# A change to a kernel

A Trainium2 kernel in Tile for eight cores. Each change is traced through the code before it is run; then its result is given, and at the end why.

## The inputs

From the reference program:

~~~python
D_MODEL = 2048
BATCH = 1
SEQ = 256
DEPTH = 1
CHUNK = 64
Q_BLOCK = 128
EPS = 1e-6
DN_HEADS = 8
DN_DK = 128
DN_DV = 128
CONV_K = 4
FOX_HEADS = 8
FOX_DH = 128
DN_QK = DN_HEADS * DN_DK
DN_V = DN_HEADS * DN_DV
FOX_W = FOX_HEADS * FOX_DH
MIX_WIDTH = DN_V + FOX_W
CONV_CH = 2 * DN_QK + DN_V
IN_SIZES = (DN_QK, DN_QK, DN_V, DN_V, DN_HEADS, DN_HEADS, FOX_W, FOX_W, FOX_W, FOX_HEADS)
IN_WIDTH = 2 * DN_QK + 2 * DN_V + 2 * DN_HEADS + 3 * FOX_W + FOX_HEADS
N_GROUPS = 4
EXPERTS_PER_GROUP = 8
TOP_K = 2
D_EXPERT = 512
kernel_name = 'hybrid_deltanet_fox_hmoe_block'
_drawn_inputs = setup_float32
def setup_float32(seed: int = 0) -> dict:
    key = jax.random.key(0)
    ks = jax.random.split(key, 24)
    f32 = jnp.float32
    L, D = DEPTH, D_MODEL
    nrm = lambda k_, shape, fan: jax.random.normal(k_, shape, f32) * (fan ** -0.5)
    dt = jax.random.uniform(ks[8], (L, DN_HEADS), f32, 0.001, 0.1)
    return {
        'x': jax.random.normal(ks[0], (BATCH, SEQ, D), f32),
        'c': jax.random.normal(ks[1], (BATCH, D), f32),
        'w_ada': nrm(ks[2], (L, D, 6 * D), D),
        'b_ada': 0.01 * jax.random.normal(ks[3], (L, 6 * D), f32),
        'norm1_g': 1.0 + 0.01 * jax.random.normal(ks[4], (L, D), f32),
        'w_in': nrm(ks[5], (L, D, IN_WIDTH), D),
        'conv_w': nrm(ks[6], (L, CONV_K, CONV_CH), CONV_K),
        'a_log': jnp.log(jax.random.uniform(ks[7], (L, DN_HEADS), f32, 1.0, 16.0)),
        'dt_bias': dt + jnp.log(-jnp.expm1(-dt)),
        'dn_onorm_g': 1.0 + 0.01 * jax.random.normal(ks[9], (L, DN_DV), f32),
        'fox_f_bias': jax.random.uniform(ks[10], (L, FOX_HEADS), f32, 1.0, 3.0),
        'w_out': nrm(ks[11], (L, MIX_WIDTH, D), MIX_WIDTH),
        'norm2_g': 1.0 + 0.01 * jax.random.normal(ks[12], (L, D), f32),
        'w_router_group': nrm(ks[13], (L, D, N_GROUPS), D),
        'b_router_group': 0.01 * jax.random.normal(ks[14], (L, N_GROUPS), f32),
        'w_router_expert': nrm(ks[15], (L, D, N_GROUPS * EXPERTS_PER_GROUP), D),
        'b_router_expert': 0.01 * jax.random.normal(ks[16], (L, N_GROUPS * EXPERTS_PER_GROUP), f32),
        'w1': nrm(ks[17], (L, N_GROUPS, EXPERTS_PER_GROUP, D, D_EXPERT), D),
        'w3': nrm(ks[18], (L, N_GROUPS, EXPERTS_PER_GROUP, D, D_EXPERT), D),
        'w2': nrm(ks[19], (L, N_GROUPS, EXPERTS_PER_GROUP, D_EXPERT, D), D_EXPERT),
        'final_g': 1.0 + 0.01 * jax.random.normal(ks[20], (D,), f32),
    }
def setup_float32(seed=0):
    import zlib
    import numpy as np
    out = dict(_drawn_inputs(seed))
    spreads = {}
    factors = {'norm1_g': 3.947,
     'dn_onorm_g': 2.68,
     'norm2_g': 3.351,
     'b_router_group': 32.671,
     'b_router_expert': 3.198,
     'final_g': 32.804}
    for name, (base, spread) in spreads.items():
        noise = np.random.default_rng([zlib.crc32(name.encode()), seed]).standard_normal(out[name].shape)
        drawn = base * np.exp(spread * noise) if base else spread * noise
        out[name] = __import__('jax').numpy.asarray(drawn.astype(out[name].dtype))
    for name, factor in factors.items():
        out[name] = (out[name] * factor).astype(out[name].dtype)
    return out
def setup_inputs():
    return {k: jnp.asarray(v).astype(jnp.bfloat16) for k, v in setup_float32(0).items()}
~~~

## The kernel

This version passes the check below. Parts that the changes do not touch are left out, as marked.

~~~python
import numpy as np
import ml_dtypes
import concourse.bass as bass
import concourse.tile as tile
from concourse import mybir
F32 = mybir.dt.float32
BF = mybir.dt.bfloat16
I32 = mybir.dt.int32
AF = mybir.ActivationFunctionType
OP = mybir.AluOpType
AX = mybir.AxisListType
GROUPS = [list(range(8))]
ALL = ("core_a", "core_b", "hbm")
D = 2048
EPS = 1e-6
NEG = -1e30
DEPTH = 2
SHIFT = 0
def input_shard_spec():
    return {
        "w_out": (None, None, ALL),
        "w1": (None, ("core_a", "core_b"), "hbm", None, None),
        "w3": (None, ("core_a", "core_b"), "hbm", None, None),
        "w2": (None, ("core_a", "core_b"), "hbm", None, None),
        "a_log": (None, ALL),
        "dt_bias": (None, ALL),
        "fox_f_bias": (None, ALL),
    }
def _consts():
    p = np.arange(128)[:, None]
    f = np.arange(128)[None, :]
# ... lines 32 to 44 left out
    cb = [ident, neg_strict, neg_incl, low_incl_neg] + lvls + [tri_strict, np.ones((128, 128)), iota1]
    cb = np.concatenate([c.astype(np.float32) for c in cb], axis=1)
# ... lines 47 to 49 left out
    cf = np.concatenate([c.astype(np.float32) for c in [ident, tri_incl, np.ones((128, 128)), sel]], axis=1)
    return cb.astype(ml_dtypes.bfloat16), cf
def kernel(tc, ins, outs):
    nc = tc.nc
    v, s, g, pe, sy = nc.vector, nc.scalar, nc.gpsimd, nc.tensor, nc.sync
    def mm(out, l, r, start=True, stop=True, **kw):
        return pe.matmul(out, lhsT=l, rhs=r, start=start, stop=stop, **kw)
    cbn, cfn = _consts()
    cb_d = nc.inline_tensor(cbn, name="cb_const")
    cf_d = nc.inline_tensor(cfn, name="cf_const")
    x_in = ins["x"]
    pid = sy.partition_id()
# ... lines 62 to 67 left out
    def slot(i, name, n=8192):
        return sp_.tile([128, n], BF, name=name, tag=f"s{i}", bufs=1)
    cb = per.tile([128, cbn.shape[1]], BF, name="cb")
    cf = per.tile([128, cfn.shape[1]], F32, name="cf")
    ident_b = cb[:, 0:128]
# ... lines 73 to 77 left out
    ones_b = cb[:, 1536:1664]
    iota1 = cb[:, 1664:1728]
    ident = cf[:, 0:128]
    tri = cf[:, 128:256]
    ones = cf[:, 256:384]
    sel = cf[0:16, 384:392]
    mh = per.tile([128, 2], F32, name="mh")
    g.memset(mh[:], -0.5)
    MH = lambda ap_: mh[:, 0:ap_.shape[1]]
    att = ExitStack()
    ap = att.enter_context(tc.sbuf_pool(name="ap", bufs=1))
    a2 = att.enter_context(tc.sbuf_pool(name="a2", bufs=1))
    wo = a2.tile([128, 16, 256], BF, name="wo")
    oall = [a2.tile([128, 8, 512], BF, name=f"oall{a}") for a in range(2)]
    chain = []
    def bulk(out, in_, eng=None):
        i = (eng or sy).dma_start(out=out, in_=in_)
        if len(chain) >= DEPTH:
            tc.add_manual_dep(i.ins, chain[-DEPTH].ins.name,
                              mybir.DependencyInfo(mybir.DependencyClass.Sync, mybir.DependencyReason.DATA), reason="queue depth")
        if chain:
            tc.add_manual_dep(i.ins, chain[-1].ins.name,
                              mybir.DependencyInfo(mybir.DependencyClass.NoSync, mybir.DependencyReason.DATA), reason="queue order")
        chain.append(i)
        return i
    def after(i, j):
        tc.add_manual_dep(i.ins, j.ins.name,
                          mybir.DependencyInfo(mybir.DependencyClass.NoSync, mybir.DependencyReason.DATA), reason="order")
    def ldc(name, src, shape, eng=g, dt=BF, pool=per):
        tl = pool.tile(shape, dt, name=name)
        eng.dma_start(out=tl[:], in_=src)
        return tl
    cT = per.tile([128, 16], BF, name="cT")
    sy.dma_start(out=cT[:], in_=ins["c"][0, :].rearrange("(p k) -> p k", k=16))
    bada = per.tile([1, 6, 256], BF, name="bada")
# ... lines 113 to 115 left out
    cw = ap.tile([128, 3, 4], BF, name="cw")
# ... lines 117 to 119 left out
    al = ap.tile([128, 3], BF, name="al")
# ... lines 121 to 123 left out
    xsl = a2.tile([128, 2, 256], BF, name="xsl")
    g.dma_start(out=xsl[:], in_=x_in[0, :, bass.ds(pid_g * 256, 256)].rearrange("(t p) d -> p t d", p=128))
    n2s = per.tile([128, 2], BF, name="n2s")
    g.dma_start(out=n2s[:], in_=ins["norm2_g"][0, bass.ds(pid_g * 256, 256)].rearrange("(k p) -> p k", p=128), allow_slow_non_contiguous=True)
    fgr = per.tile([1, 256], BF, name="fgr")
    g.dma_start(out=fgr[:], in_=ins["final_g"][bass.ds(pid_g * 256, 256)].rearrange("(o n) -> o n", o=1))
    wr = per.tile([128, 2, 36], BF, name="wr")
    g.dma_start(out=wr[:, :, 0:4], in_=ins["w_router_group"][0, bass.ds(pid_g * 256, 256), :].rearrange("(k p) n -> p k n", p=128))
    g.dma_start(out=wr[:, :, 4:36], in_=ins["w_router_expert"][0, bass.ds(pid_g * 256, 256), :].rearrange("(k p) n -> p k n", p=128))
    br = per.tile([1, 36], BF, name="br")
    s.dma_start(out=br[:, 0:4], in_=ins["b_router_group"][:, :])
    s.dma_start(out=br[:, 4:36], in_=ins["b_router_expert"][:, :])
    s.dma_start(out=cb[:], in_=cb_d[:, :])
    s.dma_start(out=cf[:], in_=cf_d[:, :])
    xs_ = slot(6, "xs")
    x_sb = xs_[:, 0:4096].rearrange("p (t d) -> p t d", t=2)
    xT = xs_[:, 4096:8192].rearrange("p (k t) -> p k t", k=16)
    wada = ins["w_ada"][0].rearrange("(p k) n -> p k n", k=16)
    PARTS = (0, 1, 3, 4, 2, 5)
    wa = []
    def load_ada(gi, sl):
        tl = slot(sl, f"wa{gi}")[:].rearrange("p (j k n) -> p j k n", j=2, k=16)
        for j in range(2):
            c0 = PARTS[2 * gi + j]
            bulk(tl[:, j], wada[:, :, bass.ds(pid * 256 + c0 * D, 256)])
        wa.append(tl)
    load_ada(0, 0)
    bulk(x_sb, x_in[0].rearrange("(t p) d -> p t d", p=128))
    load_ada(1, 4)
    winX = slot(1, "winX", 16 * 515)[:].rearrange("p (k n) -> p k n", k=16)
    winY = slot(2, "winY")[:, 0:16 * 384].rearrange("p (k n) -> p k n", k=16)
    wi = ins["w_in"][0].rearrange("(k p) n -> p k n", p=128)
    WC = {}
    for nm, w_, o_, c0 in (("k", winX, 0, 1024), ("vb", winX, 384, 6160), ("q", winX, 128, 0), ("v", winX, 256, 2048),
                           ("qb", winY, 128, 4112), ("kb", winY, 256, 5136), ("z", winY, 0, 3072)):
        WC[nm] = w_[:, :, o_:o_ + 128]
        bulk(WC[nm], wi[:, :, bass.ds(pid * 128 + c0, 128)])
        if nm == "vb":
            for i, c1 in enumerate((4096, 4104, 7184)):
                sy.dma_start(out=winX[:, :, 512 + i:513 + i], in_=wi[:, :, bass.ds(pid + c1, 1)], allow_slow_non_contiguous=True)
    wvg = winX[:, :, 384:515]
    load_ada(2, 5)
    bulk(wo[:], ins["w_out"][0].rearrange("(k p) n -> p k n", p=128))
    W = {}
    def load_w(n, e, tl, dma):
        if n == "w2":
            tv = tl[:].rearrange("p (k n) -> p k n", k=4)
            src = ins[n][0, 0, e].rearrange("(k p) n -> p k n", p=128)
            h = 2
        else:
            tv = tl[:].rearrange("p (k n) -> p k n", k=16)
            src = ins[n][0, 0, e].rearrange("(k p) n -> p k n", p=128)
            h = 8
        for i in range(2):
            dma(tv[:, i * h:(i + 1) * h], src[:, i * h:(i + 1) * h])
        W[n, e] = tv
    wz = per.tile([128, 128], BF, name="wz")
    v.memset(wz[:], 0.0)
    ps = ExitStack()
    pp = ps.enter_context(tc.psum_pool(name="pp", bufs=1))
    def PS(name, shape, tag, bufs=None, dt=F32):
        return pp.tile(shape, dt, name=name, tag=tag, bufs=bufs)
    A = lambda name, shape, dt=F32: PS(name, shape, "A", 3, dt)
    B = lambda name, shape, dt=F32: PS(name, shape, "B", 3, dt)
    C = lambda name, shape, dt=F32: PS(name, shape, "C", 2, dt)
    def warm(n, name, l=None, x=None, pool=None):
        pt = C("warm" + name, [128, 512])
        for _ in range(n):
            mm(pt[:], wz[:, 0:128] if l is None else l, wz[:].unsqueeze(1).to_broadcast([128, 4, 128]) if x is None else x)
    warm(16, "a")
    sc = per.tile([128, 16], F32, name="sc")
    s.activation(sc[:], cT[:], AF.Silu)
    chl = per.tile([128, 16, 2], BF, name="chl")
    v.tensor_copy(chl[:, :, 0], sc[:])
    v.tensor_tensor(chl[:, :, 1], sc[:], chl[:, :, 0], OP.subtract)
    e0 = per.tile([1, 2], BF, name="e0")
    v.memset(e0[:, 0:1], 1.0)
    v.memset(e0[:, 1:2], 0.0)
    def modrows(gi, name):
        pt = A("pm" + name, [2, 2, 256])
        rt = ap.tile([2, 512], F32, name="rows" + name, tag="rows", bufs=2)
        for j in range(2):
            for k in range(16):
                mm(pt[:, j, :], chl[:, k, :], wa[gi][:, j, k, :], start=(k == 0), stop=False, skip_group_check=True)
            mm(pt[:, j, :], e0[:], bada[:, PARTS[2 * gi + j], :], start=False, stop=True, skip_group_check=True)
            v.tensor_copy(rt[:, j * 256:(j + 1) * 256], pt[:, j, :])
        return rt
    def allgather(dst, src, pat):
        with tc.collective(replica_groups=GROUPS, shared_outs=[dst], sems=1) as cc:
            (recv,) = cc.sems
            inc = cc.remote_dma_broadcast_einops(dst, src, remote_sem=recv, repeat=pat)
            cc.wait_inc(recv, inc, acquire=[dst])
    rowsA = modrows(0, "A")
    rall = ap.tile([16, 512], F32, name="rall", tag="rall")
    allgather(rall[:], rowsA[:], "R p c -> S (R p) c")
    pn = B("pn", [128, 2, 16], BF)
    pe.transpose(pn[:, 0, :], n1r[:], ident_b[0:16, 0:16])
    pe.transpose(pn[:, 1, :], n2r[:], ident_b[0:16, 0:16])
    n12 = per.tile([128, 2, 16], F32, name="n12")
    v.tensor_copy(n12[:], pn[:])
    for kq in range(4):
        pt = B(f"xtp{kq}", [128, 4, 256], BF)
        for kk in range(4):
            k = 4 * kq + kk
            for t in range(2):
                pe.transpose(pt[:, kk, t * 128:(t + 1) * 128], x_sb[:, t, k * 128:(k + 1) * 128], ident_b)
        (v.tensor_copy if kq % 2 else s.copy)(xT[:, 4 * kq:4 * kq + 4, :], pt[:])
    ssx = per.tile([128, 2], F32, name="ssx")
    hhl = slot(3, "hhl", 16 * 514)[:].rearrange("p (k n) -> p k n", k=16)
    for t in range(2):
        junk = hhl[:, 8 * t:8 * t + 8, 0:256]
        s.activation(junk, x_sb[:, t, :].rearrange("p (a b) -> p a b", a=8), AF.Square, accum_out=ssx[:, t:t + 1])
    rx = per.tile([128, 2], F32, name="rx")
    v.tensor_scalar(rx[:], ssx[:], 1.0 / D, EPS, OP.mult, OP.add)
    g.tensor_tensor(rx[:], rx[:], MH(rx[:]), OP.pow)
    alf = per.tile([128, 3], F32, name="alf")
    cwf = per.tile([128, 3, 4], F32, name="cwf")
    def rep(col, name, eng, tag=None, bufs=None):
        t_ = ap.tile([128, 128], F32, name=name, tag=tag or name, bufs=bufs or 1)
        eng.tensor_scalar(t_[:], ones, col, None, OP.mult)
        return t_
    def cols(rall_, name):
        pt = A("pc" + name, [128, 4, 8])
        for q in range(4):
            mm(pt[:, q, :], rall_[:, q * 128:(q + 1) * 128], sel)
        return pt[:].rearrange("p (j h) r -> p j r h", h=2)
    k2 = lambda tl: tl.rearrange("p (r h) -> p r h", h=2)
    warm(12, "b")
    pcA = cols(rall, "A")
    s1 = per.tile([128, 16], F32, name="s1")
    i_s1 = v.scalar_tensor_tensor(k2(s1[:]), pcA[:, 1], 1.0, k2(n12[:, 0, :]), OP.add, OP.mult)
    for k in range(16):
        s.activation(hhl[:, k, 0:256], xT[:, k, :], AF.Copy, scale=s1[:, k:k + 1])
        v.scalar_tensor_tensor(hhl[:, k, 256:512], xT[:, k, :], s1[:, k:k + 1], hhl[:, k, 0:256], OP.mult, OP.subtract)
        if k == 0:
            shv = hhl[:, :, 512].rearrange("p (r h) -> p r h", h=2)
            v.tensor_copy(shv, pcA[:, 0])
            v.tensor_tensor(hhl[:, :, 513].rearrange("p (r h) -> p r h", h=2), pcA[:, 0], shv, OP.subtract)
    prr = B("prr", [128, 256])
    for t in range(2):
        mm(prr[:, t * 128:(t + 1) * 128], rep(rx[:, t:t + 1], f"rrx{t}", v, "rp", 3)[:], ident)
    Rr = ap.tile([128, 256], F32, name="Rr")
    v.tensor_copy(Rr[:], prr[:])
    def projT(name, pool):
        pt = pool("pj" + name, [128, 258])
        w = WC[name]
        for k in range(16):
            mm(pt[:], w[:, k], hhl[:, k, 256:514], start=(k == 0), stop=False, skip_group_check=True)
            mm(pt[:, 0:256], w[:, k], hhl[:, k, 0:256], start=False, stop=(k == 15), skip_group_check=True)
        cc_ = ap.tile([128, 1], F32, name="cc" + name)
        v.tensor_reduce(cc_[:], pt[:, 256:258], AX.X, OP.add)
        return pt, cc_
    after(v.tensor_copy(alf[:], al[:]), i_s1)
    after(v.tensor_copy(cwf[:], cw[:]), i_s1)
    qkv = ap.tile([128, 3, 256], F32, name="qkv")
    CI = {"q": 0, "k": 1, "v": 2}
    def conv(nm):
        i = CI[nm]
        pt, cc_ = projT(nm, A)
        pad = ap.tile([128, 259], F32, name=f"pad{i}", tag="pad", bufs=2)
        v.memset(pad[:, 0:3], 0.0)
        v.tensor_tensor(pad[:, 3:259], pt[:, 0:256], Rr[:], OP.mult)
        s.activation(pad[:, 3:259], pad[:, 3:259], AF.Identity, bias=cc_[:])
        y = ap.tile([128, 256], F32, name=f"cy{i}", tag="cy", bufs=2)
        v.tensor_scalar(y[:], pad[:, 0:256], cwf[:, i, 0:1], None, OP.mult)
        for j in range(1, 4):
            v.scalar_tensor_tensor(y[:], pad[:, j:j + 256], cwf[:, i, j:j + 1], y[:], OP.mult, OP.add)
        s.activation(qkv[:, i, :], y[:], AF.Silu)
    conv("k")
    rowsB = modrows(1, "B")
    gates = ap.tile([128, 2, 3], F32, name="gates")
    vb = ap.tile([128, 2, 128], F32, name="vb")
    pvt = [A(f"pjv{t}", [128, 131]) for t in range(2)]
    pcv = C("pcv", [2, 131])
    for k in range(16):
        mm(pcv[:], hhl[:, k, 512:514], wvg[:, k], k == 0, k == 15)
        for t in range(2):
            for hl in range(2):
                mm(pvt[t][:], hhl[:, k, hl * 256 + t * 128:hl * 256 + (t + 1) * 128], wvg[:, k], start=(k == 0 and hl == 0), stop=(k == 15 and hl == 1))
    cvr = ap.tile([2, 131], F32, name="cvr")
    s.copy(cvr[:], pcv[:])
    pcb_ = C("pcbv", [128, 131])
    mm(pcb_[:], ones[0:2, :], cvr[:])
    cvb = ap.tile([128, 131], F32, name="cvb")
# ... lines 308 to 310 left out
    gx = ap.tile([128, 2, 3], F32, name="gx")
# ... lines 312 to 315 left out
    gab = ap.tile([128, 2, 3], F32, name="gab")
# ... lines 317 to 319 left out
    sp = ap.tile([128, 2, 3], F32, name="sp")
    v.scalar_tensor_tensor(sp[:], gx[:], 0.0, gab[:], OP.max, OP.add)
    nea = ap.tile([128, 1], F32, name="nea")
    s.activation(nea[:], alf[:, 0:1], AF.Exp)
    gsp = ap.tile([128, 4], F32, name="gsp")
# ... lines 325 to 328 left out
    ktok = ap.tile([128, 2, 128], F32, name="ktok")
    vtok = ap.tile([128, 2, 128], F32, name="vtok")
    def tokmaj(i, dst):
        pt = B(f"ktp{i}", [128, 2, 128])
        for t in range(2):
            pe.transpose(pt[:, t, :], qkv[:, i, t * 128:(t + 1) * 128], ident)
        s.copy(dst[:], pt[:])
# ... lines 336 to 338 left out
    gcl = ap.tile([128, 2, 4], F32, name="gcl")
    v.tensor_copy(gcl[:], pgc[:])
    gc, glast = gcl[:, 0, 0:2], gcl[:, 1, 0:2]
    fcol = ap.tile([128, 2], F32, name="fcol")
    v.tensor_copy(fcol[:, 0:1], gcl[:, 0, 2:3])
    v.tensor_tensor(fcol[:, 1:2], gcl[:, 0, 3:4], gcl[:, 1, 2:3], OP.add)
    epst = ap.tile([128, 1], F32, name="epst")
    v.memset(epst[:], EPS)
    def lognorm(i, nm):
        sq = ap.tile([128, 256], F32, name="sq" + nm, tag="sq")
        s.activation(sq[:], qkv[:, i, :], AF.Square)
        pss = B("pss" + nm, [128, 2])
        for t in range(2):
            mm(pss[:, t:t + 1], sq[:, t * 128:(t + 1) * 128], ones[:, 0:1])
        ll = ap.tile([128, 2], F32, name="ll" + nm)
        s.activation(ll[:], pss[:], AF.Ln, bias=epst[:])
        v.tensor_scalar(ll[:], ll[:], -0.5, None, OP.mult)
        return ll
    lk = lognorm(1, "k")
    cols_t = ap.tile([128, 5, 2], F32, name="cols_t")
# ... lines 359 to 361 left out
    E = [ap.tile([128, 2, 128], F32, name=f"E{t}") for t in range(2)]
    MQ = [ap.tile([128, 2, 128], F32, name=f"MQ{t}") for t in range(2)]
    def decay(t, h, col, neg, i):
        rr_ = rep(cols_t[:, col, t:t + 1], f"rc{t}{h}", v, "rp", 3)
        pe_ = B(f"pE{t}{h}", [128, 128])
        mm(pe_[:], rr_[:], ident, True, False)
        mm(pe_[:], ident_b, neg, False, True)
        s.activation(E[t][:, h, :], pe_[:], AF.Exp, bias=cols_t[:, 0, t:t + 1])
        pk = B(f"pK{t}{h}", [128, 128])
        ts = slice(t * 128, (t + 1) * 128)
        mm(pk[:], qkv[:, 1, ts], qkv[:, i, ts])
        v.tensor_tensor(MQ[t][:, h, :], pk[:], E[t][:, h, :], OP.mult)
    for t in range(2):
        decay(t, 0, 2, neg_strict, 1)
    T = [None, None]
    U = [None, None]
    X = [None, None]
    def msk_(i, t):
        m_ = ap.tile([128, 128], F32, name=f"Ms{i}{t}", tag=f"Ms{t}", bufs=3)
        (g if i > 1 else v).tensor_tensor(m_[:], MQ[t][:, 0, :], lvl[i], OP.mult)
        return m_
    for t in range(2):
        U[t] = ap.tile([128, 128], F32, name=f"U{t}")
        T[t] = ap.tile([128, 128], F32, name=f"T{t}")
        X[t] = ap.tile([128, 128], F32, name=f"X{t}")
# ... lines 387 to 410 left out
    ecol = ap.tile([128, 4, 2], F32, name="ecol")
# ... lines 412 to 414 left out
    rallB = ap.tile([16, 512], F32, name="rallB", tag="rall")
    allgather(rallB[:], rowsB[:], "R p c -> S (R p) c")
    pz, ccz = projT("z", A)
    zg = ap.tile([128, 256], F32, name="zg")
    v.tensor_tensor(zg[:], pz[:, 0:256], Rr[:], OP.mult)
    s.activation(zg[:], zg[:], AF.Silu, bias=ccz[:])
    dngf = ap.tile([128, 1], F32, name="dngf")
    v.tensor_copy(dngf[:], dng[:])
    v.tensor_scalar(zg[:], zg[:], dngf[:], None, OP.mult)
    vbt = ap.tile([128, 2, 128], F32, name="vbt", tag="vbt")
    for t in range(2):
        v.tensor_scalar(vbt[:, t, :], vtok[:, t, :], ecol[:, 2, t:t + 1], None, OP.mult)
    kd0 = ap.tile([128, 128], F32, name="kd0")
    v.tensor_scalar(kd0[:], ktok[:, 0, :], ecol[:, 0, 0:1], None, OP.mult)
    wk1 = ap.tile([128, 128], F32, name="wk1")
# ... lines 430 to 432 left out
    u0 = ap.tile([128, 128], F32, name="u0")
# ... lines 434 to 436 left out
    w1T = ap.tile([128, 128], F32, name="w1T")
# ... lines 438 to 440 left out
    S1 = ap.tile([128, 128], F32, name="S1")
# ... lines 442 to 445 left out
    vn1 = ap.tile([128, 128], F32, name="vn1")
# ... lines 447 to 449 left out
    oq = ap.tile([128, 128], F32, name="oq")
    v.tensor_scalar(oq[:], pqs[:], ecol[:, 3, 1:2], None, OP.mult)
    po = C("po", [128, 2, 128])
    mm(po[:, 0, :], MQ[0][:, 1, :], u0[:])
    mm(po[:, 1, :], MQ[1][:, 1, :], vn1[:])
    oa = ap.tile([128, 2, 128], F32, name="oa", tag="vbt")
    v.tensor_copy(oa[:, 0, :], po[:, 0, :])
    v.tensor_tensor(oa[:, 1, :], oq[:], po[:, 1, :], OP.add)
    so = ap.tile([128, 2], F32, name="so")
    jo = ap.tile([128, 128], BF, name="jo")
    for t in range(2):
        s.activation(jo[:], oa[:, t, :], AF.Square, accum_out=so[:, t:t + 1])
    ro = ap.tile([128, 2], F32, name="ro")
    v.tensor_scalar(ro[:], so[:], 1.0 / 128, EPS, OP.mult, OP.add)
    g.tensor_tensor(ro[:], ro[:], MH(ro[:]), OP.pow)
    osend = [a2.tile([128, 2, 256], BF, name=f"osend{a}") for a in range(2)]
    of = ap.tile([128, 2, 256], F32, name="of")
    pot = B("pot", [128, 256])
    for t in range(2):
        v.tensor_scalar(oa[:, t, :], oa[:, t, :], ro[:, t:t + 1], None, OP.mult)
        pe.transpose(pot[:, t * 128:(t + 1) * 128], oa[:, t, :], ident)
    v.tensor_tensor(of[:, 0, :], pot[:], zg[:], OP.mult)
    def hilo(a):
        v.tensor_copy(osend[a][:, 0, :], of[:, a, :])
        v.tensor_tensor(osend[a][:, 1, :], of[:, a, :], osend[a][:, 0, :], OP.subtract)
    hilo(0)
    pq, ccq = projT("qb", A)
    qb = ap.tile([128, 256], F32, name="qb")
    v.tensor_tensor(qb[:], pq[:, 0:256], Rr[:], OP.mult)
    v.tensor_scalar(qb[:], qb[:], ccq[:], float(128.0 ** -0.5), OP.add, OP.mult)
    pkb, cck = projT("kb", A)
    kb = ap.tile([128, 256], F32, name="kb")
    v.tensor_tensor(kb[:], pkb[:, 0:256], Rr[:], OP.mult)
    v.tensor_scalar(kb[:], kb[:], cck[:], None, OP.add)
    rf = [rep(fcol[:, t:t + 1], f"rf{t}", v) for t in range(2)]
    rsum = ap.tile([128, 2], F32, name="rsum")
    pf = [None, None]
    for t in range(2):
# ... lines 488 to 494 left out
        nm = ap.tile([128, 1], F32, name=f"nm{t}")
        v.tensor_reduce(nm[:], pl[:], AX.X, OP.max, negate=True)
        pf[t] = ap.tile([128, n], F32, name=f"pf{t}")
# ... lines 498 to 503 left out
    pT = ap.tile([128, 3, 128], F32, name="pT")
    v.tensor_copy(pT[:], ptp[:])
    pob = C("pob", [128, 2, 128])
    mm(pob[:, 0, :], pT[:, 0, :], vb[:, 0, :])
    mm(pob[:, 1, :], pT[:, 1, :], vb[:, 0, :], True, False)
    mm(pob[:, 1, :], pT[:, 2, :], vb[:, 1, :], False, True)
    ob = ap.tile([128, 2, 128], F32, name="ob")
    for t in range(2):
        v.tensor_scalar(ob[:, t, :], pob[:, t, :], rsum[:, t:t + 1], None, OP.mult)
    pobt = B("pobt", [128, 256])
    for t in range(2):
        pe.transpose(pobt[:, t * 128:(t + 1) * 128], ob[:, t, :], ident)
    s.copy(of[:, 1, :], pobt[:])
    hilo(1)
    rowsC = modrows(2, "C")
    pcB = cols(rallB, "B")
    sh2 = per.tile([128, 16], F32, name="sh2")
    s2 = per.tile([128, 16], F32, name="s2")
# ... lines 522 to 524 left out
    for j in range(2):
        for k in range(2):
            mm(pl2[:, j, k:k + 1], rowsB[:, j * 256 + k * 128:j * 256 + (k + 1) * 128], ones[0:2, 0:1])
    sh2s = per.tile([128, 2], F32, name="sh2s")
    s2s = per.tile([128, 2], F32, name="s2s")
# ... lines 530 to 533 left out
    g12 = per.tile([128, 2, 256], F32, name="g12")
# ... lines 535 to 537 left out
    fgb = per.tile([128, 256], F32, name="fgb")
    s.copy(fgb[:], pfg[:])
    wrs = per.tile([128, 2, 36], F32, name="wrs")
    wrf = per.tile([128, 2, 36], F32, name="wrf")
# ... lines 542 to 544 left out
    pay = per.tile([128, 110], F32, name="pay")
# ... lines 546 to 556 left out
    x1 = per.tile([128, 2, 256], F32, name="x1")
    x1s = per.tile([128, 366], F32, name="x1s")
    x1sb = x1s[:].bitcast(BF)
    x1T = a2.tile([128, 2, 256], F32, name="x1T")
    for t in range(2):
        pt = A(f"pmix{t}", [128, 256])
# ... lines 563 to 569 left out
        v.tensor_tensor(x1[:, t, :], x1[:, t, :], xsl[:, t, :], OP.add)
        s.copy(x1sb[:, t * 256:(t + 1) * 256], x1[:, t, :])
        jx = a2.tile([128, 256], BF, name=f"jx{t}", tag="jx")
        s.activation(jx[:], x1[:, t, :], AF.Square, accum_out=pay[:, t * 37 + 36:t * 37 + 37])
        pxt = B(f"pxt{t}", [128, 2, 128])
        for k in range(2):
            pe.transpose(pxt[:, k, :], x1[:, t, k * 128:(k + 1) * 128], ident)
        v.tensor_copy(x1T[:, :, t * 128:(t + 1) * 128], pxt[:])
        pr = B(f"pr{t}", [128, 36])
        for k in range(2):
            mm(pr[:], x1T[:, k, t * 128:(t + 1) * 128], wrs[:, k, :], k == 0, k == 1)
        v.tensor_copy(pay[:, t * 37:t * 37 + 36], pr[:])
    v.tensor_copy(x1s[:, 256:366], pay[:])
    LW = [("w1", 0, 0), ("w3", 0, 6), ("w1", 1, 4), ("w3", 1, 1), ("w1", 2, 2), ("w3", 2, 3), ("w1", 3, 5)]
    for n, e, sl in LW:
        load_w(n, e, slot(sl, f"w_{n}_{e}"), bulk)
    att.close()
    moe = ExitStack()
    w2p = moe.enter_context(tc.sbuf_pool(name="w2p", bufs=1, reuse_waits="tile"))
    m1 = moe.enter_context(tc.sbuf_pool(name="m1", bufs=1, reuse_waits="tile"))
    for n, e in (("w3", 3), ("w2", 0)):
        load_w(n, e, w2p.tile([128, 8192], BF, name=f"w_{n}_{e}"), bulk)
    x1all = m1.tile([128, 8, 366], F32, name="x1all")
    x1allb = x1all[:].bitcast(BF)
    allgather(x1all[:], x1s[:], "R p c -> S p R c")
    warm(12, "c", x1allb[:, 0, 0:128], x1allb[:, 0, 0:512])
    sump = per.tile([128, 110], F32, name="sump")
    payall = x1all[:, :, 256:366]
    v.tensor_reduce(sump[:], payall.rearrange("p r c -> p c r"), AX.X, OP.add)
    pbr = A("pbr", [128, 36])
    mm(pbr[:], ones_b[0:1, :], br[:])
    cst = per.tile([128, 36], F32, name="cst")
    v.tensor_tensor(cst[:], pbr[:], sump[:, 74:110], OP.add)
    r2 = per.tile([128, 2], F32, name="r2")
    lg = per.tile([128, 2, 36], F32, name="lg")
    mask4 = per.tile([128, 2, 4], BF, name="mask4")
    comb4 = per.tile([128, 2, 4], F32, name="comb4")
    for t in range(2):
        v.tensor_scalar(r2[:, t:t + 1], sump[:, t * 37 + 36:t * 37 + 37], 1.0 / D, EPS, OP.mult, OP.add)
        g.tensor_tensor(r2[:, t:t + 1], r2[:, t:t + 1], MH(r2[:, t:t + 1]), OP.pow)
        v.scalar_tensor_tensor(lg[:, t, :], sump[:, t * 37:t * 37 + 36], r2[:, t:t + 1], cst[:], OP.mult, OP.add)
        ng = per.tile([128, 1], F32, name=f"ng{t}")
        v.tensor_reduce(ng[:], lg[:, t, 0:4], AX.X, OP.max, negate=True)
        eg = per.tile([128, 4], F32, name=f"eg{t}")
        sg_ = per.tile([128, 1], F32, name=f"sg{t}")
        s.activation(eg[:], lg[:, t, 0:4], AF.Exp, bias=ng[:], accum_out=sg_[:])
        pen = per.tile([128, 4], F32, name=f"pen{t}")
        v.tensor_scalar(pen[:], lg[:, t, 0:4], ng[:], 0.0, OP.add, OP.is_lt)
        v.tensor_scalar(pen[:], pen[:], NEG, None, OP.mult)
        elm = per.tile([128, 4, 8], F32, name=f"elm{t}")
        v.tensor_tensor(elm[:], lg[:, t, 4:36].rearrange("p (a b) -> p a b", a=4), pen[:].unsqueeze(2).to_broadcast([128, 4, 8]), OP.add)
        mx = per.tile([128, 8], F32, name=f"mx{t}")
        v.max(mx[:], elm[:].rearrange("p a b -> p (a b)"))
        nm1 = per.tile([128, 1], F32, name=f"nm1{t}")
        v.tensor_scalar(nm1[:], mx[:, 0:1], -1.0, None, OP.mult)
        ee = per.tile([128, 32], F32, name=f"ee{t}")
        s.activation(ee[:], elm[:].rearrange("p a b -> p (a b)"), AF.Exp, bias=nm1[:])
        den = per.tile([128, 1], F32, name=f"den{t}")
# ... lines 628 to 630 left out
        msk = per.tile([128, 32], F32, name=f"msk{t}")
        v.tensor_scalar(msk[:], elm[:].rearrange("p a b -> p (a b)"), mx[:, 1:2], None, OP.is_ge)
        v.tensor_scalar(ee[:], ee[:], den[:], None, OP.mult)
        v.tensor_copy(mask4[:, t, :], msk[:, bass.ds(pid_v * 4, 4)])
        v.tensor_copy(comb4[:, t, :], ee[:, bass.ds(pid_v * 4, 4)])
    ppos = A("ppos", [128, 3, 4])
    mm(ppos[:, 0, :], tri_strict_b, mask4[:, 0, :])
    mm(ppos[:, 1, :], ones_b, mask4[:, 0, :], True, False)
    mm(ppos[:, 1, :], tri_strict_b, mask4[:, 1, :], False, True)
    mm(ppos[:, 2, :], ones_b, mask4[:, 0, :], True, False)
    mm(ppos[:, 2, :], ones_b, mask4[:, 1, :], False, True)
    pos1 = per.tile([128, 2, 4], F32, name="pos1")
    v.scalar_tensor_tensor(pos1[:], ppos[:, 0:2, :], 1.0 + SHIFT, mask4[:], OP.add, OP.mult)
    cmax = per.tile([128, 1], F32, name="cmax")
    v.tensor_reduce(cmax[:], ppos[:, 2, :], AX.X, OP.max)
    cnti = per.tile([128, 1], I32, name="cnti")
    v.tensor_scalar(cnti[:], cmax[:], float(SHIFT), None, OP.add)
    x1n_lhs = lambda t, k: x1allb[:, k // 2, t * 256 + (k % 2) * 128:t * 256 + (k % 2) * 128 + 128]
    ps.close()
    def gather(pool, posb, b, GB=4):
        Sg = m1.tile([128, 2, 4, 64], BF, name=f"Sg{b}", tag="Sg")
        for t in range(2):
            for e in range(4):
                v.tensor_scalar(Sg[:, t, e, :], iota1, posb[:, t, e:e + 1], r2[:, t:t + 1], OP.is_equal, OP.mult)
        hT = m1.tile([128, 16, 256], BF, name=f"hT{b}", tag="hT")
        for k in range(16):
            pt = pool.tile([128, 256], F32, name=f"pgt{b}_{k}", tag="gt", bufs=GB)
            for t in range(2):
                mm(pt[:], x1n_lhs(t, k), Sg[:, t].rearrange("p e s -> p (e s)"), t == 0, t == 1)
            if k % 2 == 0:
                v.tensor_scalar(hT[:, k], pt[:], s2[:, k:k + 1], sh2[:, k:k + 1], OP.mult, OP.add)
            else:
                s.activation(hT[:, k], pt[:], AF.Identity, bias=sh2[:, k:k + 1], scale=s2[:, k:k + 1])
        return hT
    def up(pool, hT, e, hid, b, UB=2):
        pgt = {}
        for n in ("w1", "w3"):
            pgt[n] = pool.tile([128, 4, 64], F32, name=f"p{n}{e}_{b}", tag="u" + n, bufs=UB)
            for ft in range(4):
                for k in range(16):
                    mm(pgt[n][:, ft, :], W[n, e][:, k, ft * 128:(ft + 1) * 128], hT[:, k, e * 64:(e + 1) * 64], k == 0, k == 15)
        us = m1.tile([128, 4, 64], BF, name=f"us{e}_{b}", tag="us", bufs=2)
        s.activation(us[:], pgt["w1"][:], AF.Silu)
        v.tensor_tensor(hid[:, e], pgt["w3"][:], us[:], OP.mult)
    def swt(pool, posb, b, GB=4):
        Sw = m1.tile([128, 2, 4, 64], BF, name=f"Sw{b}", tag="Sw")
        SwT = m1.tile([128, 2, 256], BF, name=f"SwT{b}", tag="SwT")
        for t in range(2):
            for e in range(4):
                v.tensor_scalar(Sw[:, t, e, :], iota1, posb[:, t, e:e + 1], comb4[:, t, e:e + 1], OP.is_equal, OP.mult)
        for pr_ in range(2):
            for t in range(2):
                ptt = pool.tile([128, 128], BF, name=f"pswt{b}_{pr_}{t}", tag="gt", bufs=GB)
                pe.transpose(ptt[:], Sw[:, t, 2 * pr_:2 * pr_ + 2, :].rearrange("p a b -> p (a b)"), ident_b)
                v.tensor_copy(SwT[:, pr_, t * 128:(t + 1) * 128], ptt[:])
        return SwT
    def down(pool, hid, y_sb, pr_, b, YB=2):
        py = pool.tile([128, 4, 512], F32, name=f"py{b}_{pr_}", tag="y", bufs=YB)
        for ft in range(4):
            for hf in range(2):
                e = 2 * pr_ + hf
                for cbk in range(4):
                    mm(py[64 * hf:64 * hf + 64, cbk, :], hid[:, e, ft, :], W["w2", e][:, ft, cbk * 512:(cbk + 1) * 512], ft == 0, ft == 3)
        for cbk in range(4):
            (v.tensor_copy if cbk % 2 else s.copy)(y_sb[:, pr_, cbk * 512:(cbk + 1) * 512], py[:, cbk, :])
    def combine(pool, SwT, y_sb, ypart, b, YB=2):
        for t in range(2):
            pc = pool.tile([128, 4, 512], F32, name=f"pcmb{b}_{t}", tag="y", bufs=YB)
            for cbk in range(4):
                for pr_ in range(2):
                    mm(pc[:, cbk, :], SwT[:, pr_, t * 128:(t + 1) * 128], y_sb[:, pr_, cbk * 512:(cbk + 1) * 512], pr_ == 0, pr_ == 1)
            for cbk in range(4):
                dst = ypart[:, t, cbk * 512:(cbk + 1) * 512]
                if b:
                    v.tensor_tensor(dst, pc[:, cbk, :], dst, OP.add)
                else:
                    (v.tensor_copy if cbk % 2 else s.copy)(dst, pc[:, cbk, :])
    hid = m1.tile([128, 4, 4, 64], BF, name="hid")
    with tc.psum_pool(name="pm", bufs=1) as pm:
        hT = gather(pm, pos1, 0)
        SwT = swt(pm, pos1, 0)
        for e in range(4):
            up(pm, hT, e, hid, 0)
    load_w("w2", 1, slot(0, "w_w2_1"), bulk)
    load_w("w2", 2, slot(6, "w_w2_2"), bulk)
    load_w("w2", 3, slot(4, "w_w2_3"), bulk)
    yy = slot(5, "yy")
    y_sb = yy[:, 0:4096].rearrange("p (a d) -> p a d", a=2)
    ypart = yy[:, 4096:8192].rearrange("p (t d) -> p t d", t=2)
    with tc.psum_pool(name="pd", bufs=1) as pd:
        for pr_ in range(2):
            down(pd, hid, y_sb, pr_, 0)
        combine(pd, SwT, y_sb, ypart, 0)
    nmax = nc.values_load(cnti[0:1, 0:1], min_val=0, max_val=256 + SHIFT)
    with tc.If(nmax > 64):
        with tc.psum_pool(name="po", bufs=1) as po_:
            for b in range(1, 4):
                posb = m1.tile([128, 2, 4], F32, name=f"posb{b}", tag="posb")
                v.tensor_scalar(posb[:], pos1[:], -64.0 * b, None, OP.add)
                hTb = gather(po_, posb, b, 2)
                SwTb = swt(po_, posb, b, 2)
                hidb = m1.tile([128, 4, 4, 64], BF, name=f"hid{b}", tag="hid")
                for e in range(4):
                    load_w("w1", e, slot(0, f"ow1_{b}{e}"), sy.dma_start)
                    load_w("w3", e, slot(2, f"ow3_{b}{e}"), sy.dma_start)
                    up(po_, hTb, e, hidb, b, 1)
                for pr_ in range(2):
                    load_w("w2", 2 * pr_, slot(6, f"ow2_{b}{pr_}0"), sy.dma_start)
                    load_w("w2", 2 * pr_ + 1, slot(4, f"ow2_{b}{pr_}1"), sy.dma_start)
                    down(po_, hidb, y_sb, pr_, b, 1)
                combine(po_, SwTb, y_sb, ypart, b, 1)
    ff = slot(1, "ff")
    yred = m1.tile([128, 2, 256], BF, name="yred")
    x2 = m1.tile([128, 2, 256], F32, name="x2")
    fs = [m1.tile([128, 130], F32, name=f"fs{t}") for t in range(2)]
    fall = [ff[:, 2080 * t:2080 * t + 2080].bitcast(F32).rearrange("p (r c) -> p r c", r=8) for t in range(2)]
    fallb = [ff[:, 2080 * t:2080 * t + 2080].rearrange("p (r c) -> p r c", r=8) for t in range(2)]
    ssf = m1.tile([128, 2], F32, name="ssf")
    for t in range(2):
        v.memset(fs[t][:, 128:130], 0.0)
    with tc.collective(replica_groups=GROUPS, shared_outs=[yred[:], fall[0], fall[1]], shared_ins=[ypart], sems=4) as cc:
        incs = [cc.remote_dma_broadcast_einops(yred[:, t, :], ypart[:, t, :], remote_sem=cc.sems[t], reduce="R p (S c) -> S p c", op=OP.add)
                for t in range(2)]
        for t in range(2):
            cc.wait_inc(cc.sems[t], incs[t], acquire=[yred[:, t, :]], acquire_for_writing=[ypart[:, t, :]])
            v.tensor_tensor(x2[:, t, :], yred[:, t, :], g12[:, 1, :], OP.mult)
            v.tensor_tensor(x2[:, t, :], x2[:, t, :], x1[:, t, :], OP.add)
            jx = m1.tile([128, 256], BF, name=f"jy{t}", tag="jy")
# ... lines 759 to 770 left out
        sy.dma_start(out=outs[0][0, t * 128:(t + 1) * 128, :], in_=ot.rearrange("p r c -> p (r c)"))
# ... lines 772 to 774 left out
~~~

## The check

Each version is built for the chip and then run in the instruction-level simulator with its race detector on. The run must end, and the outputs must be finite and agree with the reference within bounds. A version can fail by a data race, a semaphore race, a deadlock, NaN or inf, wrong values, a read of memory that it has not written, or a refusal by the build. The simulator fills memory that was never written with NaN and refuses most reads of bytes that still belong to an earlier tile. Tile gives a tile its slot at its first write; tiles of one tag take their slots in the order in which the code first writes them, while other ready work may be reordered; a deadlock over slots is found when the kernel is built. The race detector takes semaphore waits and drains, with what follows from them, as order. Queue order serves between TensorE's matmuls and transposes, except in the row-tile case below; on another engine it does not order a compute instruction's write after an earlier compute instruction's read, whatever the distance. It also counts as data races, when nothing orders them, two engines on one PSUM bank and 32-partition quadrant, reads included; two matmuls from different row tiles of one tiling mode into one bank and quadrant; and two Pool instructions in which different Q7 cores both read or both write the same 16 partitions, the cores being counted from each operand's start partition. A wait on an engine's compute instruction covers its earlier compute instructions. Most reads of SBUF or PSUM bytes last written under another tensor's name are refused, padding included.

## Change 1, to the kernel above

~~~diff
--- before.py
+++ after.py
@@ -90,8 +90,12 @@
     wo = a2.tile([128, 16, 256], BF, name="wo")
     oall = [a2.tile([128, 8, 512], BF, name=f"oall{a}") for a in range(2)]
     chain = []
+    hold = []
     def bulk(out, in_, eng=None):
         i = (eng or sy).dma_start(out=out, in_=in_)
+        while hold:
+            tc.add_manual_dep(i.ins, hold.pop().ins.name,
+                              mybir.DependencyInfo(mybir.DependencyClass.Sync, mybir.DependencyReason.DATA), reason="after exchange")
         if len(chain) >= DEPTH:
             tc.add_manual_dep(i.ins, chain[-DEPTH].ins.name,
                               mybir.DependencyInfo(mybir.DependencyClass.Sync, mybir.DependencyReason.DATA), reason="queue depth")
@@ -133,8 +137,6 @@
     br = per.tile([1, 36], BF, name="br")
     s.dma_start(out=br[:, 0:4], in_=ins["b_router_group"][:, :])
     s.dma_start(out=br[:, 4:36], in_=ins["b_router_expert"][:, :])
-    s.dma_start(out=cb[:], in_=cb_d[:, :])
-    s.dma_start(out=cf[:], in_=cf_d[:, :])
     xs_ = slot(6, "xs")
     x_sb = xs_[:, 0:4096].rearrange("p (t d) -> p t d", t=2)
     xT = xs_[:, 4096:8192].rearrange("p (k t) -> p k t", k=16)
@@ -148,22 +150,9 @@
             bulk(tl[:, j], wada[:, :, bass.ds(pid * 256 + c0 * D, 256)])
         wa.append(tl)
     load_ada(0, 0)
+    bulk(cb[:], cb_d[:, :])
     bulk(x_sb, x_in[0].rearrange("(t p) d -> p t d", p=128))
-    load_ada(1, 4)
-    winX = slot(1, "winX", 16 * 515)[:].rearrange("p (k n) -> p k n", k=16)
-    winY = slot(2, "winY")[:, 0:16 * 384].rearrange("p (k n) -> p k n", k=16)
-    wi = ins["w_in"][0].rearrange("(k p) n -> p k n", p=128)
-    WC = {}
-    for nm, w_, o_, c0 in (("k", winX, 0, 1024), ("vb", winX, 384, 6160), ("q", winX, 128, 0), ("v", winX, 256, 2048),
-                           ("qb", winY, 128, 4112), ("kb", winY, 256, 5136), ("z", winY, 0, 3072)):
-        WC[nm] = w_[:, :, o_:o_ + 128]
-        bulk(WC[nm], wi[:, :, bass.ds(pid * 128 + c0, 128)])
-        if nm == "vb":
-            for i, c1 in enumerate((4096, 4104, 7184)):
-                sy.dma_start(out=winX[:, :, 512 + i:513 + i], in_=wi[:, :, bass.ds(pid + c1, 1)], allow_slow_non_contiguous=True)
-    wvg = winX[:, :, 384:515]
-    load_ada(2, 5)
-    bulk(wo[:], ins["w_out"][0].rearrange("(k p) n -> p k n", p=128))
+    bulk(cf[:], cf_d[:, :])
     W = {}
     def load_w(n, e, tl, dma):
         if n == "w2":
@@ -186,10 +175,12 @@
     A = lambda name, shape, dt=F32: PS(name, shape, "A", 3, dt)
     B = lambda name, shape, dt=F32: PS(name, shape, "B", 3, dt)
     C = lambda name, shape, dt=F32: PS(name, shape, "C", 2, dt)
-    def warm(n, name, l=None, x=None, pool=None):
+    def warm(n, name, l=None, x=None, aft=None):
         pt = C("warm" + name, [128, 512])
         for _ in range(n):
-            mm(pt[:], wz[:, 0:128] if l is None else l, wz[:].unsqueeze(1).to_broadcast([128, 4, 128]) if x is None else x)
+            i = mm(pt[:], wz[:, 0:128] if l is None else l, wz[:].unsqueeze(1).to_broadcast([128, 4, 128]) if x is None else x)
+            if aft is not None:
+                after(i, aft)
     warm(16, "a")
     sc = per.tile([128, 16], F32, name="sc")
     s.activation(sc[:], cT[:], AF.Silu)
@@ -199,6 +190,7 @@
     e0 = per.tile([1, 2], BF, name="e0")
     v.memset(e0[:, 0:1], 1.0)
     v.memset(e0[:, 1:2], 0.0)
+    i_rows = [None]
     def modrows(gi, name):
         pt = A("pm" + name, [2, 2, 256])
         rt = ap.tile([2, 512], F32, name="rows" + name, tag="rows", bufs=2)
@@ -206,7 +198,7 @@
             for k in range(16):
                 mm(pt[:, j, :], chl[:, k, :], wa[gi][:, j, k, :], start=(k == 0), stop=False, skip_group_check=True)
             mm(pt[:, j, :], e0[:], bada[:, PARTS[2 * gi + j], :], start=False, stop=True, skip_group_check=True)
-            v.tensor_copy(rt[:, j * 256:(j + 1) * 256], pt[:, j, :])
+            i_rows[0] = v.tensor_copy(rt[:, j * 256:(j + 1) * 256], pt[:, j, :])
         return rt
     def allgather(dst, src, pat):
         with tc.collective(replica_groups=GROUPS, shared_outs=[dst], sems=1) as cc:
@@ -214,6 +206,22 @@
             inc = cc.remote_dma_broadcast_einops(dst, src, remote_sem=recv, repeat=pat)
             cc.wait_inc(recv, inc, acquire=[dst])
     rowsA = modrows(0, "A")
+    hold.append(i_rows[0])
+    load_ada(1, 4)
+    winX = slot(1, "winX", 16 * 515)[:].rearrange("p (k n) -> p k n", k=16)
+    winY = slot(2, "winY")[:, 0:16 * 384].rearrange("p (k n) -> p k n", k=16)
+    wi = ins["w_in"][0].rearrange("(k p) n -> p k n", p=128)
+    WC = {}
+    for nm, w_, o_, c0 in (("k", winX, 0, 1024), ("vb", winX, 384, 6160), ("q", winX, 128, 0), ("v", winX, 256, 2048),
+                           ("qb", winY, 128, 4112), ("kb", winY, 256, 5136), ("z", winY, 0, 3072)):
+        WC[nm] = w_[:, :, o_:o_ + 128]
+        bulk(WC[nm], wi[:, :, bass.ds(pid * 128 + c0, 128)])
+        if nm == "vb":
+            for i, c1 in enumerate((4096, 4104, 7184)):
+                sy.dma_start(out=winX[:, :, 512 + i:513 + i], in_=wi[:, :, bass.ds(pid + c1, 1)], allow_slow_non_contiguous=True)
+    wvg = winX[:, :, 384:515]
+    load_ada(2, 5)
+    bulk(wo[:], ins["w_out"][0].rearrange("(k p) n -> p k n", p=128))
     rall = ap.tile([16, 512], F32, name="rall", tag="rall")
     allgather(rall[:], rowsA[:], "R p c -> S (R p) c")
     pn = B("pn", [128, 2, 16], BF)
@@ -226,7 +234,7 @@
         for kk in range(4):
             k = 4 * kq + kk
             for t in range(2):
-                pe.transpose(pt[:, kk, t * 128:(t + 1) * 128], x_sb[:, t, k * 128:(k + 1) * 128], ident_b)
+                i_tr = pe.transpose(pt[:, kk, t * 128:(t + 1) * 128], x_sb[:, t, k * 128:(k + 1) * 128], ident_b)
         (v.tensor_copy if kq % 2 else s.copy)(xT[:, 4 * kq:4 * kq + 4, :], pt[:])
     ssx = per.tile([128, 2], F32, name="ssx")
     hhl = slot(3, "hhl", 16 * 514)[:].rearrange("p (k n) -> p k n", k=16)
@@ -248,7 +256,7 @@
             mm(pt[:, q, :], rall_[:, q * 128:(q + 1) * 128], sel)
         return pt[:].rearrange("p (j h) r -> p j r h", h=2)
     k2 = lambda tl: tl.rearrange("p (r h) -> p r h", h=2)
-    warm(12, "b")
+    warm(12, "b", aft=i_tr)
     pcA = cols(rall, "A")
     s1 = per.tile([128, 16], F32, name="s1")
     i_s1 = v.scalar_tensor_tensor(k2(s1[:]), pcA[:, 1], 1.0, k2(n12[:, 0, :]), OP.add, OP.mult)
@@ -289,8 +297,8 @@
         for j in range(1, 4):
             v.scalar_tensor_tensor(y[:], pad[:, j:j + 256], cwf[:, i, j:j + 1], y[:], OP.mult, OP.add)
         s.activation(qkv[:, i, :], y[:], AF.Silu)
+    rowsB = modrows(1, "B")
     conv("k")
-    rowsB = modrows(1, "B")
     gates = ap.tile([128, 2, 3], F32, name="gates")
     vb = ap.tile([128, 2, 128], F32, name="vb")
     pvt = [A(f"pjv{t}", [128, 131]) for t in range(2)]
@@ -471,7 +479,7 @@
     v.tensor_tensor(of[:, 0, :], pot[:], zg[:], OP.mult)
     def hilo(a):
         v.tensor_copy(osend[a][:, 0, :], of[:, a, :])
-        v.tensor_tensor(osend[a][:, 1, :], of[:, a, :], osend[a][:, 0, :], OP.subtract)
+        return v.tensor_tensor(osend[a][:, 1, :], of[:, a, :], osend[a][:, 0, :], OP.subtract)
     hilo(0)
     pq, ccq = projT("qb", A)
     qb = ap.tile([128, 256], F32, name="qb")
@@ -514,7 +522,7 @@
     for t in range(2):
         pe.transpose(pobt[:, t * 128:(t + 1) * 128], ob[:, t, :], ident)
     s.copy(of[:, 1, :], pobt[:])
-    hilo(1)
+    i_o1 = hilo(1)
     rowsC = modrows(2, "C")
     pcB = cols(rallB, "B")
     sh2 = per.tile([128, 16], F32, name="sh2")
@@ -580,22 +588,26 @@
             mm(pr[:], x1T[:, k, t * 128:(t + 1) * 128], wrs[:, k, :], k == 0, k == 1)
         v.tensor_copy(pay[:, t * 37:t * 37 + 36], pr[:])
     v.tensor_copy(x1s[:, 256:366], pay[:])
-    LW = [("w1", 0, 0), ("w3", 0, 6), ("w1", 1, 4), ("w3", 1, 1), ("w1", 2, 2), ("w3", 2, 3), ("w1", 3, 5)]
+    LW = [("w1", 0, 0), ("w3", 0, 6), ("w1", 1, 4), ("w3", 1, 1), ("w1", 2, 2), ("w3", 2, 3)]
     for n, e, sl in LW:
+        if (n, e) == ("w3", 2):
+            hold.append(i_o1)
         load_w(n, e, slot(sl, f"w_{n}_{e}"), bulk)
     att.close()
     moe = ExitStack()
     w2p = moe.enter_context(tc.sbuf_pool(name="w2p", bufs=1, reuse_waits="tile"))
     m1 = moe.enter_context(tc.sbuf_pool(name="m1", bufs=1, reuse_waits="tile"))
-    for n, e in (("w3", 3), ("w2", 0)):
-        load_w(n, e, w2p.tile([128, 8192], BF, name=f"w_{n}_{e}"), bulk)
     x1all = m1.tile([128, 8, 366], F32, name="x1all")
     x1allb = x1all[:].bitcast(BF)
     allgather(x1all[:], x1s[:], "R p c -> S p R c")
     warm(12, "c", x1allb[:, 0, 0:128], x1allb[:, 0, 0:512])
     sump = per.tile([128, 110], F32, name="sump")
     payall = x1all[:, :, 256:366]
-    v.tensor_reduce(sump[:], payall.rearrange("p r c -> p c r"), AX.X, OP.add)
+    i_sump = v.tensor_reduce(sump[:], payall.rearrange("p r c -> p c r"), AX.X, OP.add)
+    hold.append(i_sump)
+    load_w("w1", 3, slot(5, "w_w1_3"), bulk)
+    for n, e in (("w3", 3), ("w2", 0)):
+        load_w(n, e, w2p.tile([128, 8192], BF, name=f"w_{n}_{e}"), bulk)
     pbr = A("pbr", [128, 36])
     mm(pbr[:], ones_b[0:1, :], br[:])
     cst = per.tile([128, 36], F32, name="cst")
@@ -638,7 +650,8 @@
     mm(ppos[:, 1, :], ones_b, mask4[:, 0, :], True, False)
     mm(ppos[:, 1, :], tri_strict_b, mask4[:, 1, :], False, True)
     mm(ppos[:, 2, :], ones_b, mask4[:, 0, :], True, False)
-    mm(ppos[:, 2, :], ones_b, mask4[:, 1, :], False, True)
+    i_pp = mm(ppos[:, 2, :], ones_b, mask4[:, 1, :], False, True)
+    warm(6, "d", x1allb[:, 0, 0:128], x1allb[:, 0, 0:512], aft=i_pp)
     pos1 = per.tile([128, 2, 4], F32, name="pos1")
     v.scalar_tensor_tensor(pos1[:], ppos[:, 0:2, :], 1.0 + SHIFT, mask4[:], OP.add, OP.mult)
     cmax = per.tile([128, 1], F32, name="cmax")
@@ -674,7 +687,7 @@
         v.tensor_tensor(hid[:, e], pgt["w3"][:], us[:], OP.mult)
     def swt(pool, posb, b, GB=4):
         Sw = m1.tile([128, 2, 4, 64], BF, name=f"Sw{b}", tag="Sw")
-        SwT = m1.tile([128, 2, 256], BF, name=f"SwT{b}", tag="SwT")
+        SwT = m1.tile([128, 2, 256], BF, name=f"SwT{b}", tag=f"SwT{min(b, 1)}")
         for t in range(2):
             for e in range(4):
                 v.tensor_scalar(Sw[:, t, e, :], iota1, posb[:, t, e:e + 1], comb4[:, t, e:e + 1], OP.is_equal, OP.mult)
@@ -693,18 +706,17 @@
                     mm(py[64 * hf:64 * hf + 64, cbk, :], hid[:, e, ft, :], W["w2", e][:, ft, cbk * 512:(cbk + 1) * 512], ft == 0, ft == 3)
         for cbk in range(4):
             (v.tensor_copy if cbk % 2 else s.copy)(y_sb[:, pr_, cbk * 512:(cbk + 1) * 512], py[:, cbk, :])
-    def combine(pool, SwT, y_sb, ypart, b, YB=2):
+    ypx = m1.tile([128, 2, D], BF, name="ypx")
+    g.memset(ypx[:], 0.0)
+    def combine(pool, SwT, y_sb, b, YB=2):
         for t in range(2):
             pc = pool.tile([128, 4, 512], F32, name=f"pcmb{b}_{t}", tag="y", bufs=YB)
             for cbk in range(4):
                 for pr_ in range(2):
                     mm(pc[:, cbk, :], SwT[:, pr_, t * 128:(t + 1) * 128], y_sb[:, pr_, cbk * 512:(cbk + 1) * 512], pr_ == 0, pr_ == 1)
             for cbk in range(4):
-                dst = ypart[:, t, cbk * 512:(cbk + 1) * 512]
-                if b:
-                    v.tensor_tensor(dst, pc[:, cbk, :], dst, OP.add)
-                else:
-                    (v.tensor_copy if cbk % 2 else s.copy)(dst, pc[:, cbk, :])
+                dst = ypx[:, t, cbk * 512:(cbk + 1) * 512]
+                v.tensor_tensor(dst, pc[:, cbk, :], dst, OP.add)
     hid = m1.tile([128, 4, 4, 64], BF, name="hid")
     with tc.psum_pool(name="pm", bufs=1) as pm:
         hT = gather(pm, pos1, 0)
@@ -714,13 +726,8 @@
     load_w("w2", 1, slot(0, "w_w2_1"), bulk)
     load_w("w2", 2, slot(6, "w_w2_2"), bulk)
     load_w("w2", 3, slot(4, "w_w2_3"), bulk)
-    yy = slot(5, "yy")
-    y_sb = yy[:, 0:4096].rearrange("p (a d) -> p a d", a=2)
-    ypart = yy[:, 4096:8192].rearrange("p (t d) -> p t d", t=2)
-    with tc.psum_pool(name="pd", bufs=1) as pd:
-        for pr_ in range(2):
-            down(pd, hid, y_sb, pr_, 0)
-        combine(pd, SwT, y_sb, ypart, 0)
+    y_sb = slot(5, "yy")[:, 0:4096].rearrange("p (a d) -> p a d", a=2)
+    W0 = dict(W)
     nmax = nc.values_load(cnti[0:1, 0:1], min_val=0, max_val=256 + SHIFT)
     with tc.If(nmax > 64):
         with tc.psum_pool(name="po", bufs=1) as po_:
@@ -729,16 +736,22 @@
                 v.tensor_scalar(posb[:], pos1[:], -64.0 * b, None, OP.add)
                 hTb = gather(po_, posb, b, 2)
                 SwTb = swt(po_, posb, b, 2)
-                hidb = m1.tile([128, 4, 4, 64], BF, name=f"hid{b}", tag="hid")
+                hidb = m1.tile([128, 4, 4, 64], BF, name=f"hid{b}", tag="hidb")
                 for e in range(4):
-                    load_w("w1", e, slot(0, f"ow1_{b}{e}"), sy.dma_start)
+                    load_w("w1", e, slot(1, f"ow1_{b}{e}"), sy.dma_start)
                     load_w("w3", e, slot(2, f"ow3_{b}{e}"), sy.dma_start)
                     up(po_, hTb, e, hidb, b, 1)
                 for pr_ in range(2):
-                    load_w("w2", 2 * pr_, slot(6, f"ow2_{b}{pr_}0"), sy.dma_start)
-                    load_w("w2", 2 * pr_ + 1, slot(4, f"ow2_{b}{pr_}1"), sy.dma_start)
+                    load_w("w2", 2 * pr_, slot(1, f"ow2_{b}{pr_}0"), sy.dma_start)
+                    load_w("w2", 2 * pr_ + 1, slot(2, f"ow2_{b}{pr_}1"), sy.dma_start)
                     down(po_, hidb, y_sb, pr_, b, 1)
-                combine(po_, SwTb, y_sb, ypart, b, 1)
+                combine(po_, SwTb, y_sb, b, 1)
+    W.update(W0)
+    with tc.psum_pool(name="pd", bufs=1) as pd:
+        for pr_ in range(2):
+            down(pd, hid, y_sb, pr_, 0)
+        combine(pd, SwT, y_sb, 0)
+    ypart = ypx[:]
     ff = slot(1, "ff")
     yred = m1.tile([128, 2, 256], BF, name="yred")
     x2 = m1.tile([128, 2, 256], F32, name="x2")
~~~

### Trace

1. The hunks, in order.
- `bulk`: drains a new list `hold` into Sync edges onto the next DMA.
- `cb`, `cf` loads: from the scalar queue to `bulk`.
- `load_ada(1,4)`, `winX`, `winY`, `load_ada(2,5)`, `wo`: moved after `rowsA`.
- `warm`: parameter `aft`. `i_rows`, `i_tr`, `i_o1`, `i_sump`, `i_pp` keep handles.
- `rowsB` moves before `conv("k")` (PSUM tag A, `rows`).
- `w_w1_3` (tag s5), `w_w3_3`, `w_w2_0` move after the x1 exchange.
- New `warm(6,"d")` in tag C.
- `SwT` tag splits; `hidb` gets its own tag; `ypx` replaces half of `yy`.
- Block 0's down and combine go after the `If`; the overflow uses slots 1 and 2; `W0` saves the weights.

2. Can a `hold` edge close a cycle? `hold.append(i_rows[0])` names the last copy of `rowsA`. It needs `wa[0]`, `chl`, `bada` and `e0`. `wa[0]` is filled by `load_ada(0, 0)`, whose two bulks precede the append, and `hold` is empty then. The first receiver is the first DMA of `load_ada(1,4)`, not an input of `rowsA`.
The second, `i_o1`, is placed on the first half of `w3,2` in slot 3. Its producers need `hhl`, the `qb`/`kb` projections and attention, all fed by earlier bulks. Slot 3's old tile `hhl` is finished by those projections anyway.
The third, `i_sump`, needs `x1all`, made from `x1s`, which needs `wo` and the first half's data. The receiver is `w1,3`, read only in `up(3)`. All edges point backwards.

3. The queue chain: after five early bulks (`wa0` twice, `cb`, `x_sb`, `cf`), each waits for completion of the one two before it and is queued behind the last. Removing w1_3 from LW leaves twelve half loads; w1_3, w3_3, w2_0 and then w2_1..3 follow in the same list. The DMA completion is taken through a Sync edge; on the Trainium skill's DMA page the same queue is not a substitute for such a wait.

4. Are `cb` and `cf` read before they arrive? The first printed readers after the new loads are the `pn` transposes and the `x_sb` transposes (`ident_b`), then `cols` and `rep`. All are traced after `bulk(cf[:], ...)`, so the read-after-write waits follow. The constants' contents are partly unseen but not altered.

5. Names: `WC`, `wvg`, `winX` are assigned after `rowsA`; first reads are `projT("k")` and the `pvt` loop, later. `wa[1]` and `wa[2]` are appended before `modrows(1)` and `modrows(2)`. `i_tr` is bound in the transpose loop before `warm(12,"b")`. These edges are TensorE to TensorE and point to earlier instructions.

6. Does moving `rowsB` jam tag A with three slots? First writes now: pmA, pcA, pmB, pjk, pjv0, pjv1. pjk takes pmA's slot, free after two copies. pjv0 takes pcA's, whose readers are `s1` and the two `hhl` shift operations, all earlier than `conv("k")`. pjv1 takes pmB's, freed by the copies into `rowsB`. Tag `rows` has two buffers: A, B, then C after A's exchange. Nothing waits on a later tile.

7. `warm(6,"d")`: moving operand `x1allb[:, 0, 0:512]` is 512 bf16, the first 256 of 366 fp32 words; the sender wrote them by `s.copy(x1sb...)`. Output [128, 512] F32 is one bank of tag C. It is traced before `ps.close()`, and each matmul starts its group. No NaN source.

8. Does the overflow branch destroy tiles that block 0 needs afterwards? Held across the `If`: `hid` (tag hid), `SwT0`, `ypx`, w2 of expert 0 (w2p), w2_1 (slot 0), w2_2 (slot 6), w2_3 (slot 4). Inside, `ow1` and the even w2 use slot 1, `ow3` and the odd w2 use slot 2, where w3_1 and w1_2 have had their last reads in `up(1)` and `up(2)`. `hidb` and `SwT1` are separate tags. For b=1, 2, 3 the tag stays SwT1. No held slot is requested again inside, so no slot cycle arises.

9. Does `W` point to overflow tiles in the last `down`? `W0 = dict(W)` is taken after w2_3 is registered; `W.update(W0)` restores all twelve keys. Python runs the branch once at trace time, so this is necessary, and it is present.

10. `yy` is now first written inside the branch. If the branch is skipped, who orders `y_sb` after w1_3 in slot 5? The copies in `down` read `py`, made by matmuls that follow `up(3)` on TensorE and read `hid[:, 3]`, produced from `up(3)`'s results. So the w1_3 reads have completed by dependence through `hid`, whichever way the branch goes. The first half of `yy` is fully written, pr_ 0 and 1, before `combine` reads it. How the builder books a slot first used in a branch is unseen.

11. Who writes `ypx` before `dst` is read? `g.memset(ypx[:], 0.0)` covers [128, 2, 2048] on every path, ahead of the `If`. Pool writes SBUF, legal. `combine` adds PSUM `pc` to SBUF `dst`: one PSUM input, which the Trainium skill's PSUM page permits. Block sums merely change order. `ypart = ypx[:]` keeps [128, 2, 2048], and both t rows are complete before the exchange.

12. PSUM: `po_` uses gt 2, u 1+1, y 4 = 8 banks; it closes before `pd`, with y 2×4 = 8. `pm` is 4+2+2 = 8. No overlap in scope.

13. Space, in bytes per partition in the late phase. Slots: 5×16384 + 16480 + 16448 = 114848. w2p: 32768. m1: x1all 11712, ypx 8192, hT 8192, hid and hidb 4096, Sg 1024, Sw 1024, SwT 2048, us 1024, x2 2048, yred 1024, fs 1088, jy 512, small 64: 42048. Together 189664. `per`, printed tiles and the likely n1r/n2r: about 20350. Total near 210000 against about 208 KiB, the usable size the Trainium skill gives on its SBUF page. It fits by about 3 KB; tiles in omitted lines could eat this, and the growth is 11264.

14. `ff` in slot 1 follows ow tiles rather than w3_1. Its readers in the branch are matmuls; the exchange's `shared_outs` takes `ff` as before, after the tile's release. Fine.

15. Weighing: no printed line yields a race, a stale read or a cycle. The riskiest new access is `y_sb` first written inside the branch, closed by the dependence through `hid` and by `down` rewriting the whole half. Remaining doubts are the tight space and the builder's handling of that tile. The forecast is a pass.

Verdict before the run: it passes the check (chance of passing: 75 in 100).

### Result

The version passed the check.

## Why change 1 passed

A near version deadlocked:

~~~text
concourse.bass_interp.DeadlockException: Deadlock detected!
Tile SwT1_2150 (needed by I-2069, BassTileConditionalBlock from kernel.py::732) is waiting for a slot of tag 'SwT' of pool 'm1' (bufs=1); all of that tag's slots are held by SwT0_1491.
If the tiles on a line above must be live at the same time, raise bufs= for their tag or give some of them another tag.
Core 0, ins I-4375, BassTilePoolBoundary (alloc boundary of pool pd) from kernel.py::750 deadlocked waiting for instruction I-4374, BassTilePoolBoundary (release boundary of pool po) from kernel.py::733 to complete in instruction I-4375
[cut]
~~~

From that version to this one:

~~~diff
--- before.py
+++ after.py
@@ -688,5 +688,5 @@
     def swt(pool, posb, b, GB=4):
         Sw = m1.tile([128, 2, 4, 64], BF, name=f"Sw{b}", tag="Sw")
-        SwT = m1.tile([128, 2, 256], BF, name=f"SwT{b}", tag="SwT")
+        SwT = m1.tile([128, 2, 256], BF, name=f"SwT{b}", tag=f"SwT{min(b, 1)}")
         for t in range(2):
             for e in range(4):
~~~

The change turns on the reordering of block 0 around the `If`. `swt(pm, pos1, 0)` writes SwT0 before the branch, but its reader, `combine(pd, SwT, y_sb, 0)`, now stands after it. Inside the branch, `swt(po_, posb, b, 2)` requests SwT1, SwT2 and SwT3. If all share a tag with `bufs=1`, SwT1 needs the slot that SwT0 gives up only after that later `combine`, and the `combine` needs pool `pd`.

The near version shows this: the conditional block needs SwT1_2150, tag 'SwT' is held by SwT0_1491, and the alloc boundary of `pd` waits for the release boundary of `po`. The deciding rule comes from that message: tiles live together need more buffers or different tags.

In this version `tag=f"SwT{min(b, 1)}"` gives block 0 its own tag. Blocks 1 to 3 share SwT1, each released by its own `combine` inside the branch. The change gives the same protection elsewhere: `hidb` has its own tag, the overflow loads use slots 1 and 2, whose tiles `up` has finished with. Apart from the slots, `W.update(W0)` restores the weight views for the later `down`. In the kernel before the change, block 0's `combine` preceded the `If`, so one `SwT` tag sufficed. The deadlock was found while building, so no program reaches a chip.

The trace in hindsight. The forecast was right. Step 8 decided it: it lists SwT0 among the tiles held across the `If`, finds that "`hidb` and `SwT1` are separate tags", and concludes that no held slot is requested again. That excludes the cycle of the near version, although step 15 ranked `y_sb` as riskier. Step 10 gives a false reason, which step 15 repeats: the `down` matmuls for `pr_` 0 read only `hid[:, 0]` and `hid[:, 1]`, and those of a taken branch read `hidb`, so the dependence through `hid[:, 3]` does not cover every write of `y_sb`. Its conclusion still holds, because all these matmuls stand behind `up(3)` on TensorE and a wait on an engine's compute instruction covers its earlier compute instructions. The recounted sums hold: 42048 for `m1`, 189664 with slots and `w2p`, 11264 of growth, eight banks each for `pm`, `po_` and `pd`. Step 13 rested partly on omitted tiles (n1r, n2r) and step 10 on unseen booking of a tile first written in a branch. The pass settles both for this build: space sufficed and `yy` caused no deadlock.

To carry over. When a consumer is moved past a conditional, list every tile it keeps alive across the branch and check that no tag among them is requested again inside without enough free slots.
